# A change to a kernel

A Trainium2 kernel in Tile. Each change is traced through the code before it is run; then its result is given, and at the end why.

## The inputs

From the reference program:

~~~python
D_MODEL = 1024
BATCH = 1
SEQ = 256
DEPTH = 2
CTX_LEN = 256
GRID_W = 64
HEAD_DIM = 64
BRANCH_W = D_MODEL // 2
ATT_HEADS = BRANCH_W // HEAD_DIM
ATT_KV_HEADS = 2
ATT_GROUP = ATT_HEADS // ATT_KV_HEADS
WINDOW = 128
BLOCK = 128
ROPE_BASE = 10000.0
NEG_INF = -1e30
RWKV_HEADS = BRANCH_W // HEAD_DIM
RWKV_W = RWKV_HEADS * HEAD_DIM
W_LORA = 64
A_LORA = 64
G_LORA = 128
DECAY_SCALE = 0.606531
GN_EPS = 64e-5
S5_W = BRANCH_W
S5_GROUP_CH = 16
S5_GROUPS = S5_W // S5_GROUP_CH
S5_STATE = 64
D_FF = 2816
FFN_RES = 0.5
N_BRANCH = 3
N_MOD = 9
ALPHA = (2.0 * DEPTH) ** 0.25
BETA = (8.0 * DEPTH) ** -0.25
LN_EPS = 1e-6
ATT_Q = ATT_HEADS * HEAD_DIM
ATT_KV = ATT_KV_HEADS * HEAD_DIM
ATT_IN = ATT_Q + 2 * ATT_KV
RWKV_IN = 3 * RWKV_W + 2 * W_LORA + A_LORA + G_LORA
N_IN = ATT_IN + RWKV_IN + S5_W + N_BRANCH * D_MODEL
F32 = jnp.float32
kernel_name = 'hybrid_dit_gqa_rwkv7_s5_block'
~~~

The reference program's inputs, by name, type and shape:

~~~text
x: float32 [1, 256, 1024]
c: float32 [1, 1024]
ctx: float32 [1, 256, 1024]
c_ctx: float32 [1024]
w_ada: float32 [2, 1024, 9216]
b_ada: float32 [2, 9216]
ln_g: float32 [2, 3, 1024]
ln_b: float32 [2, 3, 1024]
ffn_w_in: float32 [2, 2, 1024, 5632]
ffn_w_out: float32 [2, 2, 2816, 1024]
w_in: float32 [2, 1024, 6208]
attn_sink: float32 [2, 8]
rwkv_mu: float32 [2, 1856]
rwkv_w0: float32 [2, 2, 512]
rwkv_w2: float32 [2, 2, 64, 512]
rwkv_a0: float32 [2, 512]
rwkv_a2: float32 [2, 64, 512]
rwkv_g2: float32 [2, 128, 512]
rwkv_k_k: float32 [2, 512]
rwkv_k_a: float32 [2, 512]
rwkv_r_k: float32 [2, 8, 64]
rwkv_gn_g: float32 [2, 512]
rwkv_gn_b: float32 [2, 512]
s5_a_re: float32 [2, 2, 32, 64]
s5_a_im: float32 [2, 2, 32, 64]
s5_log_step: float32 [2, 2, 32]
s5_b_re: float32 [2, 32, 64, 16]
s5_b_im: float32 [2, 32, 64, 16]
s5_c_re: float32 [2, 32, 16, 64]
s5_c_im: float32 [2, 32, 16, 64]
s5_d: float32 [2, 512]
s5_glu_w: float32 [2, 512, 512]
s5_glu_b: float32 [2, 512]
branch_proj: float32 [2, 3, 512, 1024]
w_out: float32 [2, 1024, 1024]
~~~

## The kernel

This version passes the check below. Parts that the changes do not touch are left out, as marked.

~~~python
import math
from contextlib import ExitStack, nullcontext
import numpy as np
import concourse.bass as bass
import concourse.tile as tile
from concourse import mybir
from concourse._compat import with_exitstack
F32 = mybir.dt.float32
F32R = mybir.dt.float32r
AF = mybir.ActivationFunctionType
ALU = mybir.AluOpType
PSUM = bass.MemoryType.PSUM
DRAM = bass.MemoryType.DRAM
D = 1024
SEQ = 256
DEPTH = 2
# ... lines 17 to 21 left out
P = 128
HIGH = 3000
class Ctx:
    def __init__(self, ctx, tc):
        self.tc, self.nc = tc, tc.nc
        nc = self.nc
        self.cp = ctx.enter_context(tc.tile_pool(name="consts", bufs=1))
        self.up = ctx.enter_context(tc.tile_pool(name="u", bufs=16))
        self.tp = ctx.enter_context(tc.tile_pool(name="tiny", bufs=2))
        self.dp = ctx.enter_context(tc.tile_pool(name="dram", bufs=1, space=DRAM))
        self.uid = 0
        self.mm = None
    def pools(self, es, name, slots, wbufs, nacc):
        self.ps = es.enter_context(self.tc.tile_pool(name=f"ps_{name}", bufs=3, space=PSUM, reuse_waits="tile"))
        self.nacc = nacc
# ... lines 37 to 42 stand in the diff
        return self.sp.tile([P, 512], F32, name=self.n(base), tag="late", bufs=12)
    def load_x(self, src, after=None):
        nc, xt = self.nc, []
        for i in range(4):
            xt.append([self.late("x") for _ in range(2)])
            if src[i] is not None:
                for h in range(2):
                    nc.sync.dma_start(xt[i][h], src[i][:, h * 512:h * 512 + 512])
        return xt
    def uslot(self, dtype=F32R, base="u"):
        return self.up.tile([P, 512], dtype, name=self.n(base), tag="u")
    def n(self, base):
        self.uid += 1
        return f"{base}_{self.uid}"
# ... lines 57 to 63 stand in the diff
        return self.ps.tile([P, 512], F32, name=self.n("pt"), tag="pt", bufs=8 - self.nacc)
    def raw(self):
        return self.wp.tile([P, 1024], F32, name=self.n("wr"), tag="wr", bufs=self.wb[0])
    def split_w(self, raw, n=1024):
        nc = self.nc
        hi = self.wp.tile([P, 1024], F32R, name=self.n("wh"), tag="wh", bufs=self.wb[1])
        lo = self.wp.tile([P, 1024], F32R, name=self.n("wl"), tag="wl", bufs=self.wb[2])
        nc.scalar.copy(hi[:, :n], raw[:, :n])
        nc.vector.tensor_tensor(lo[:, :n], raw[:, :n], hi.bitcast(F32)[:, :n], ALU.subtract)
# ... lines 73 to 77 left out
        nc.tensor.matmul(ps, wh, xl, start=False, stop=False)
# ... lines 79 to 81 left out
    def rsqrt(self, out, var, eps):
        nc = self.nc
        shape = list(out.shape)
        t = self.tp.tile(shape, F32, name=self.n("rs"), tag="rs")
        e = self.tp.tile(shape, F32, name=self.n("re"), tag="re")
# ... lines 87 to 89 left out
def ada(k, w_ada_l, b_ada_l, cond, groups, dst, rows_dram):
    nc = k.nc
    for chunks in groups:
        ps = k.tmp()
# ... lines 94 to 99 left out
        for kk in range(8):
            ws = []
# ... lines 102 to 110 left out
        rows = k.wp.tile([P, 512], F32, name=k.n("mrow"), tag="mrow", bufs=1)
# ... lines 112 to 114 left out
        pt = k.tmp()
# ... lines 116 to 123 left out
    st = k.tp.tile([P, 2, 6], F32, name=k.n("bs"), tag="bs", bufs=4)
# ... lines 125 to 134 left out
def modulate_T(k, xt, mods, shift, scale, streams=(0, 1)):
# ... lines 136 to 168 left out
    def __init__(self, k, xt, gates, g_row, b_row, res):
        self.k, self.xt, self.gates = k, xt, gates
        self.res = res
        self.g = bcast_rows(k, g_row, "g_bc")
        self.b = bcast_rows(k, b_row, "b_bc")
        self.st = {}
# ... lines 175 to 183 left out
    def finish(self, i):
        k, nc = self.k, self.k.nc
        ag, r = ln_aggr(k, self.st[i])
        for h in range(2):
            x = self.xt[i][h]
            nc.vector.tensor_scalar(x, x, ag[:, 0:1], r, ALU.subtract, ALU.mult)
            nc.vector.tensor_tensor(x, x, self.g[h], ALU.mult)
            nc.vector.tensor_tensor(x, x, self.b[h], ALU.add)
def ffn(k, side, before, mods, mrows, base, w1, w2, g_row, b_row, u, nstream=2):
# ... lines 193 to 198 left out
        pss = []
# ... lines 200 to 209 left out
        sg = k.slot(base="sg")
# ... lines 211 to 223 left out
def down(k, r, hh, hl, w, nstream):
# ... lines 225 to 227 left out
    for half in range(2):
        accs = [k.acc() for _ in range(nt)]
        for f2 in range(nf // 2):
            raw = k.raw()
            nc.sync.dma_start(raw.rearrange("p (f n) -> p f n", f=2), wv[:, 2 * f2:2 * f2 + 2, half * 512:half * 512 + 512])
            wh, wl = k.split_w(raw)
            for i in range(nt):
                tk = slice(i * P, (i + 1) * P)
                for j in range(2):
                    f = 2 * f2 + j
                    sl = slice(j * 512, j * 512 + 512)
                    first, last = f == 0, f == nf - 1
# ... lines 240 to 249 left out
C = 64
NCH = 8
PF = dict(mu=0, w0=15, a0=23, kk=27, ka=31, rk=35, gg=39, gb=43, d=47, gl=51)
NPF = 55
def load_pf(k, l, a):
    nc = k.nc
    rows = k.tp.tile([NPF, P], F32, name=k.n("pfr"), tag="pfr", bufs=1)
# ... lines 257 to 265 left out
    pt = k.tmp()
    nc.tensor.transpose(pt[:, :NPF], rows, k.ident[:NPF, :NPF])
    pf = k.tp.tile([P, NPF + 19], F32, name=k.n("pf"), tag="pf", bufs=2)
# ... lines 269 to 273 left out
def gemm_T(k, u, w, c0, n=128, tok=512):
    nc = k.nc
    uh, ul = u
    wv = w.rearrange("(k p) n -> p k n", p=P)
    out = []
    for c in range(c0, c0 + n, P):
        raw = k.raw()
        nc.sync.dma_start(raw.rearrange("p (k n) -> p k n", k=8), wv[:, :, c:c + P])
        wh, wl = k.split_w(raw)
        ps = k.acc()
        for kk in range(8):
            sl = slice(kk * P, (kk + 1) * P)
            k.mm3(ps[:, :tok], wh[:, sl], wl[:, sl], uh[kk][:, :tok], ul[kk][:, :tok], kk == 0, kk == 7)
        out.append(ps)
# ... lines 288 to 299 stand in the diff
    return o
class Rwkv:
    def __init__(self, k, l, a, u, w_in, pf, ctx_out):
        self.k, self.l, self.a, self.u, self.w, self.pf, self.ctx_out = k, l, a, u, w_in, pf, ctx_out
        nc = k.nc
        self.ns = ns = 1 + ctx_out
        self.tok = tok = 256 * ns
        zw, = gemm_T(k, u, w_in, ATT_IN + 1536, P)
        self.wlo = shift_mix(k, zw, pf, 12, tag=("lo", 3))
        nc.scalar.activation(self.wlo, self.wlo, AF.Tanh)
        za, = gemm_T(k, u, w_in, ATT_IN + 1664, P)
        self.alo = shift_mix(k, za, pf, 13, tag=("lo", 3))
        zg, = gemm_T(k, u, w_in, ATT_IN + 1728, P, tok)
        self.glo = shift_mix(k, zg, pf, 14, ns, tag=("lo", 3))
        nc.scalar.activation(self.glo[:, :tok], self.glo[:, :tok], AF.Sigmoid)
        self.yd = k.dp.tile([512, 512], F32, name=k.n("rwy"), tag=f"rwy{l}")
    def col(self, name, i):
        c = PF[name] + i
        return self.pf[:, c:c + 1]
# ... lines 319 to 337 stand in the diff
        ss = k.tmp()
        nc.tensor.matmul(ss, k.ones_bd, sq, start=True, stop=True)
        nc.scalar.activation(sq, ss, AF.Sqrt, bias=k.eps12)
        nc.vector.reciprocal(sq, sq)
        nc.vector.tensor_tensor(kk, kk, sq, ALU.mult)
        pa = k.tmp()
# ... lines 344 to 350 stand in the diff
        yield
        t = k.s("tm", 3)
        nc.vector.scalar_tensor_tensor(t[:, :tok], r[:, :tok], self.col("rk", p), kx[:, :tok], ALU.mult, ALU.mult)
        pb = k.tmp()
        nc.tensor.matmul(pb[:, :tok], k.ones_bd, t[:, :tok], start=True, stop=True)
        bonus = k.s("bo", 2)
        nc.vector.tensor_tensor(bonus[:, :tok], pb[:, :tok], v[:, :tok], ALU.mult)
        AR, BK = [], []
        pc = k.tp.tile([P, 2, NCH], F32, name=k.n("pc"), tag="pc", bufs=2)
        ch = lambda ap: ap.rearrange("p (n c) -> p n c", c=C)
        for d in range(2):
# ... lines 362 to 374 stand in the diff
            last = cum.rearrange("p (s n c) -> p s n c", s=2, c=C)[:, :, :, C - 1]
            nc.gpsimd.tensor_copy(pc[:, d].rearrange("p (s n) -> p s n", s=2), last if d else last[:, ::-1])
            ar, bk = [None, None], [None, None]
            for st in range(2):
                if d == 0:
                    pos = slice(256, 512) if st == 0 else slice(0, 256)
                    at = pos
                else:
                    pos = slice(0, 256) if st == 0 else slice(256, 512)
                    at = slice(511, 255, -1) if st == 0 else slice(255, None, -1)
# ... lines 385 to 400 left out
    def batch(self, pr):
        k, nc = self.k, self.k.nc
        AR, BK = pr["AR"], pr["BK"]
        G = [[k.sp.tile([P, 8, 128], F32, name=k.n("G"), tag="G", bufs=4) for _ in range(2)] for _ in range(2)]
        Gv = lambda u, h: G[u // 8][h][:, u % 8]
        for st in range(2):
            gw = 128 if st or self.ctx_out else 64
# ... lines 408 to 419 left out
        for st in range(2):
# ... lines 421 to 438 left out
        for X in (X0T, X0):
# ... lines 440 to 447 left out
        for st in range(2):
            for n2 in range(2):
                z = k.s("Z", 4)
                for d in range(2):
                    pv = k.tmp()
                    for j in range(2):
                        n = 2 * n2 + j
                        tok = (0 if st else 4) + (3 - n if d else n)
# ... lines 456 to 460 left out
                    zv = z.rearrange("p (n d h c) -> p n d h c", n=2, d=2, h=2)
                    p4 = pv[:, :256].rearrange("p (n h c) -> p n h c", n=2, h=2)
                    if d:
                        vt = k.sp.tile([P, 256], F32, name=k.n("vt"), tag="vt", bufs=2)
                        nc.scalar.copy(vt.rearrange("p (h n c) -> p n h c", n=2, h=2)[0:64, :, 0], p4[0:64, :, 0])
                        nc.scalar.copy(vt.rearrange("p (h n c) -> p n h c", n=2, h=2)[64:128, :, 1], p4[64:128, :, 1])
                        pv = k.tmp()
# ... lines 468 to 490 left out
        for st in range(2):
# ... lines 492 to 512 left out
            W1 = k.s("X", 4)
            nc.vector.tensor_tensor(u8(W1), u8(ps), mb(k.m32), ALU.mult)
            ps = mm(of(W1), X1T)
            X2 = k.s("X2", 3)
            nc.vector.tensor_tensor(X2, X1T, ps, ALU.subtract)
            X2T.append(X2)
            yield
        pr.update(G=Gv, BT=BT, Z=Z, T=X2T)
# ... lines 521 to 527 stand in the diff
            for n in range(4):
                Z = pr["Z"][2 * st + n // 2].rearrange("p (n d h c) -> p n d h c", n=2, d=2, h=2)[:, n % 2]
                BT = lambda d, h: pr["BT"][st][h][:, (2 * n + d) * C:(2 * n + d) * C + C]
                u0 = 8 * st + 2 * n
                py = k.tmp()
                for d in range(2):
                    for h in range(2):
                        rows, opp = slice(64 * h, 64 * h + 64), slice(64 - 64 * h, 128 - 64 * h)
                        o_ = py[opp, d * C:(d + 1) * C]
# ... lines 537 to 540 left out
                Y = k.sp.tile([P, 128], F32, name=k.n("Y"), tag="Y", bufs=2)
# ... lines 542 to 549 left out
                for h in range(2):
                    rows = slice(64 * h, 64 * h + 64)
                    src = pu[rows, :128].rearrange("p (d c) -> p d c", d=2)
# ... lines 553 to 556 left out
                last = st == 1 and n == 3
# ... lines 558 to 572 left out
                if out:
# ... lines 574 to 582 left out
                    for d in range(2):
                        c = ((3 - n if d else n) + (0 if st else 4)) * C
                        src = po[:, d * C:(d + 1) * C]
                        if d:
                            src = src[:, ::-1]
# ... lines 588 to 593 left out
    def finish(self, pr):
        k, nc, p, n = self.k, self.k.nc, pr["p"], self.tok
        o = pr["o"]
        pm = k.tmp()
        nc.tensor.matmul(pm[:, :n], k.ones_bd, o[:, :n], start=True, stop=True)
        dv = k.s("tm", 3)
        nc.vector.scalar_tensor_tensor(dv[:, :n], pm[:, :n], -1.0 / 64, o[:, :n], ALU.mult, ALU.add)
        nc.scalar.activation(o[:, :n], dv[:, :n], AF.Square)
        pv = k.tmp()
        nc.tensor.matmul(pv[:, :n], k.ones_bd, o[:, :n], start=True, stop=True)
        nc.scalar.activation(o[:, :n], pv[:, :n], AF.Sqrt, bias=k.epsgn, scale=1.0 / 64)
        nc.vector.reciprocal(o[:, :n], o[:, :n])
        nc.vector.tensor_tensor(dv[:, :n], dv[:, :n], o[:, :n], ALU.mult)
        nc.vector.tensor_scalar(dv[:, :n], dv[:, :n], self.col("gg", p), self.col("gb", p), ALU.mult, ALU.add)
        nc.gpsimd.tensor_tensor(dv[:, :n], dv[:, :n], pr["bonus"][:, :n], ALU.add)
        lg = k.sp.tile([P, P], F32, name=k.n("lg"), tag="lg", bufs=2)
        nc.sync.dma_start(lg, self.a["rwkv_g2"][self.l][:, p * P:(p + 1) * P])
        pg = k.tmp()
        nc.tensor.matmul(pg[:, :n], lg, self.glo[:, :n], start=True, stop=True)
        nc.vector.tensor_tensor(dv[:, :n], dv[:, :n], pg[:, :n], ALU.mult)
        nc.sync.dma_start(self.yd[p * P:(p + 1) * P, :n], dv[:, :n])
# ... lines 615 to 624 stand in the diff
            yield from it
# ... lines 626 to 631 stand in the diff
    nc.scalar.copy(hi[:, :n], v[:, :n])
    nc.gpsimd.tensor_tensor(lo[:, :n], v[:, :n], hi.bitcast(F32)[:, :n], ALU.subtract)
    return hi, lo
def rwkv_consts():
    s = np.arange(128)[:, None] % 64
    t = np.arange(64)[None, :]
    gm = np.concatenate([(s < t), (s <= t)], 1)
    m16 = (s // 32 == t // 32) & (s // 16 % 2 == 1) & (t // 16 % 2 == 0)
# ... lines 640 to 645 left out
def setup_consts(k, arr, table):
    nc = k.nc
    n = arr.shape[1]
    t = k.cp.tile([P, n], F32, name="cst", tag="cst")
    nc.sync.dma_start(t, arr)
    off = 0
# ... lines 652 to 679 left out
    V = k.nc.vector
# ... lines 681 to 692 left out
def s5_tables(k, l, a, res):
    nc = k.nc
    tab = k.dp.tile([P, 32, 5, 128], F32, name=k.n("s5tab"), tag=f"s5tab{l}")
    slot = k.late
# ... lines 697 to 699 left out
    are, aim, mag, th, t1, t2, lr, li = (n6[:64, i] for i in range(8))
# ... lines 701 to 707 left out
    V, G = nc.vector, nc.gpsimd
# ... lines 709 to 742 left out
    pt = k.tmp()
# ... lines 744 to 748 left out
    pr, pi = (t[:, :288].rearrange("p (n g) -> p n g", g=32) for t in (pwr, pwi))
# ... lines 750 to 760 left out
    l8 = k.l8[l]
# ... lines 762 to 767 left out
    for x, src in enumerate((pr, pi)):
# ... lines 769 to 778 left out
    for x, src in ((Br, "s5_b_re"), (Bi, "s5_b_im")):
# ... lines 780 to 784 left out
    for src in ("s5_c_re", "s5_c_im"):
# ... lines 786 to 789 left out
        pt = k.tmp()
        for q in range(4):
            nc.tensor.transpose(pt[:, q * 128:q * 128 + 128], c4[:, q], k.ident)
        ct = slot("s5ct")
# ... lines 794 to 800 left out
    for blk in range(16):
        g0 = blk * 2
        gs = slice(g0, g0 + 2)
# ... lines 804 to 820 left out
        for gi in range(2):
# ... lines 822 to 830 left out
        for gi in range(2):
# ... lines 832 to 839 left out
        for gi in range(2):
            nc.scalar.dma_start(ed[g0 + gi], e[32 * gi:32 * gi + 16, :240])
        ws = [half("s5wi") for _ in range(2)]
# ... lines 843 to 850 left out
        pt = k.tmp()
# ... lines 852 to 859 left out
    for t in range(8):
        last = nc.sync.dma_start(tab[16 * t:16 * t + 16, :, 0, :], ed[:, :, (7 - t) * 16:(7 - t) * 16 + 128].rearrange("g c x -> c g x"))
    res.update(tab=tab, last=last)
    yield
class S5:
    def __init__(self, k, l):
        self.k, self.l = k, l
        self.ud = k.dp.tile([8, 512, 64], F32, name=k.n("s5u"), tag="s5u", bufs=1)
        self.yd = k.dp.tile([8, 512, 64], F32, name=k.n("s5y"), tag="s5y", bufs=1)
    def put_u(self, q, ps):
        k, nc = self.k, self.k.nc
# ... lines 871 to 964 stand in the diff
            for i in range(4):
                nc.tensor.matmul(ps[:, :n], gw[i][:, q * P:(q + 1) * P], ge[i][:, :n], start=(i == 0), stop=(i == 3))
            s = k.slot(base="s5sg")
            nc.scalar.activation(s[:, :n], ps[:, :n], AF.Sigmoid, bias=pf[:, PF["gl"] + q:PF["gl"] + q + 1])
            nc.vector.tensor_tensor(s[:, :n], s[:, :n], ge[q][:, :n], ALU.mult)
            out.append(s)
        return out
NEG = -8e30
def att_consts():
    d = np.arange(128)
    R = np.zeros((128, 128), np.float32)
    for m in d:
        if m % 32 < 16:
            R[m + 16, m] = -1.0
        else:
            R[m - 16, m] = 1.0
    n = 16
    inv = (np.float32(10000.0) ** (-np.arange(n, dtype=np.float32) / np.float32(n))).astype(np.float32)
    t = np.arange(SEQ)
    row, col = (t // 64).astype(np.float32), (t % 64).astype(np.float32)
    pos = np.where((d % 64 < 32)[:, None], row[None, :], col[None, :]).astype(np.float32)
    ang = (pos * inv[d % 16][:, None]).astype(np.float32)
# ... lines 987 to 1062 stand in the diff
        with k.tc.high_priority(offset=ahead):
            if next(main, StopIteration) is StopIteration:
                break
        due += ratio
        while due >= 1.0:
            due -= 1.0
# ... lines 1069 to 1075 stand in the diff
    w_in = a["w_in"][l]
# ... lines 1077 to 1121 stand in the diff
            for f2 in range(4):
                raw = k.raw()
                nc.sync.dma_start(raw.rearrange("p (k n) -> p k n", k=4), wv[:, :, f2 * 256:f2 * 256 + 256])
                wh, wl = k.split_w(raw)
                for j in range(2):
                    f = 2 * f2 + j
                    sg = k.slot(base="sg")
                    nc.scalar.dma_start(sg[:, :tok], gd[b * 8 + f, :, :tok])
                    ps = k.acc()
                    for kk in range(4):
                        sl = slice(kk * 256 + j * P, kk * 256 + j * P + P)
                        k.mm3(ps[:, :tok], wh[:, sl], wl[:, sl], parts[kk][0][:, :tok], parts[kk][1][:, :tok], kk == 0, kk == 3)
                    if not done:
                        nc.vector.tensor_tensor(m[f][:, :tok], sg[:, :tok], ps[:, :tok], ALU.mult)
                    else:
# ... lines 1137 to 1152 stand in the diff
        r = Residual(k, xt, gates, a["ln_g"][l, 1], a["ln_b"][l, 1], 1.0)
        down(k, r, [p[0] for p in parts], [p[1] for p in parts], a["w_out"][l], ns)
        u = modulate_T(k, xt, mods, 6, 7, range(ns))
        spill(xt, 2 * ns)
        return u
def full(tc, cst, acst, a, out):
    nc = tc.nc
    with ExitStack() as ctx:
        k = Ctx(ctx, tc)
        setup_consts(k, cst[0], cst[1])
        k.l8 = [k.cp.tile([P, 2, 2, 32], F32, name=f"l8_{i}", tag=f"l8_{i}") for i in range(DEPTH)]
# ... lines 1164 to 1169 left out
        mods = [k.cp.tile([P, 2, 72], F32, name=f"mods{i}", tag=f"mods{i}") for i in range(DEPTH)]
        mrows = [k.dp.tile([2, 9 * D], F32, name=f"mrows{i}", tag=f"mrows{i}") for i in range(DEPTH)]
        xd = k.dp.tile([4, P, D], F32, name="xd", tag="xd")
        k.pf = [None] * DEPTH
        tabs = [None] * DEPTH
# ... lines 1175 to 1182 left out
        def spill(xt, n):
# ... lines 1184 to 1187 left out
        for l in range(DEPTH):
            ctx_out = l < DEPTH - 1
            with ExitStack() as es:
# ... lines 1191 to 1200 left out
                def side(f):
                    next(tg, None)
                    next(ag, None)
                    next(ag, None)
                def before(l=l):
                    for _ in ag:
                        pass
                    for _ in tg:
                        pass
                    tabs[l] = res["tab"]
                    with tc.issue_after(getattr(res["last"], "ins", res["last"])):
                        return k.load_x(xdram if l else xin)
# ... lines 1213 to 1221 stand in the diff
                def side(f):
                    next(ag, None)
                    next(ag, None)
                def before(l=l):
                    for _ in ag:
                        pass
                    return k.load_x(src)
                xt = ffn(k, side, before, mods[l], mrows[l], 6, a["ffn_w_in"][l, 1], a["ffn_w_out"][l, 1], a["ln_g"][l, 2], a["ln_b"][l, 2], u, 1 + ctx_out)
                if ctx_out:
# ... lines 1231 to 1254 left out
        tables.append((put(name, arr), [(n, p.shape[1]) for n, p in parts]))
# ... lines 1256 to 1260 left out
~~~

## The check

Each version is built for the chip and then run in the instruction-level simulator with its race detector on. The run must end, and the outputs must be finite and agree with the reference within bounds. A version can fail by a data race, a semaphore race, a deadlock, NaN or inf, wrong values, a read of memory that it has not written, or a refusal by the build. The simulator fills memory that was never written with NaN and refuses most reads of bytes that still belong to an earlier tile. Tile gives a tile its slot at its first write; tiles of one tag take their slots in the order in which the code first writes them, while other ready work may be reordered; a deadlock over slots is found when the kernel is built.

## Change 1, to the kernel above

~~~diff
--- before.py
+++ after.py
@@ -37,6 +37,8 @@
         self.sp = es.enter_context(self.tc.tile_pool(name=f"s_{name}", bufs=slots, reuse_waits="tile"))
         self.wp = es.enter_context(self.tc.tile_pool(name=f"w_{name}", bufs=2, reuse_waits="tile"))
         self.wb = wbufs
+    def q(self, tag, bufs):
+        return self.qp.tile([P, 512], F32, name=self.n(tag), tag=tag, bufs=bufs)
     def s(self, tag, bufs, dtype=F32):
         return self.sp.tile([P, 512], dtype, name=self.n(tag), tag=tag, bufs=bufs)
     def late(self, base):
@@ -57,7 +59,7 @@
     def slot(self, dtype=F32, base="s"):
         return self.sp.tile([P, 512], dtype, name=self.n(base), tag="s")
     def big(self, n, base):
-        return self.sp.tile([P, n], F32, name=self.n(base), tag=f"{base}", bufs=2)
+        return self.qp.tile([P, n], F32, name=self.n(base), tag=base, bufs=1)
     def acc(self):
         return self.ps.tile([P, 512], F32, name=self.n("acc"), tag="acc", bufs=self.nacc)
     def tmp(self):
@@ -288,12 +290,12 @@
     return out
 def shift_mix(k, ps, pf, row, ns=2, tag=None):
     nc = k.nc
-    zm = k.sp.tile([P, 2, 258], F32, name=k.n("zm"), tag="zm", bufs=2)
+    zm = k.qp.tile([P, 2, 258], F32, name=k.n("zm"), tag="zm", bufs=2)
     nc.gpsimd.memset(zm[:, :, 0:1], 0.0)
     nc.gpsimd.memset(zm[:, :, 257:258], 0.0)
     p2 = ps.rearrange("p (s t) -> p s t", s=2)[:, :ns]
     nc.scalar.activation(zm[:, :ns, 1:257], p2, AF.Copy, scale=pf[:, NPF + row:NPF + row + 1])
-    o = k.s(*tag)
+    o = (k.q if tag[0] == "z" else k.s)(*tag)
     o2 = o.rearrange("p (s t) -> p s t", s=2)[:, :ns]
     nc.vector.scalar_tensor_tensor(o2, p2, pf[:, row:row + 1], zm[:, :ns, 0:256], ALU.mult, ALU.add)
     nc.gpsimd.tensor_tensor(o2, o2, zm[:, :ns, 2:258], ALU.add)
@@ -319,19 +321,19 @@
     def prep(self, p, res):
         k, nc, pf, tok, ns = self.k, self.k.nc, self.pf, self.tok, self.ns
         cs = slice(p * P, (p + 1) * P)
-        lw = k.sp.tile([P, 2, P], F32, name=k.n("lw"), tag="lw", bufs=2)
+        lw = k.qp.tile([P, 2, P], F32, name=k.n("lw"), tag="lw", bufs=2)
         nc.sync.dma_start(lw[:, 0], self.a["rwkv_w2"][self.l].rearrange("d r c -> (d r) c")[:, cs])
         nc.sync.dma_start(lw[:64, 1], self.a["rwkv_a2"][self.l][:, cs])
         zk, = gemm_T(k, self.u, self.w, ATT_IN + 512 + p * P, P)
-        kx = shift_mix(k, zk, pf, 4 + p, tag=("z", 4))
+        kx = shift_mix(k, zk, pf, 4 + p, tag=("z", 2))
         yield
         zr, = gemm_T(k, self.u, self.w, ATT_IN + p * P, P, tok)
-        r = shift_mix(k, zr, pf, p, ns, tag=("z", 4))
+        r = shift_mix(k, zr, pf, p, ns, tag=("z", 2))
         yield
         zv, = gemm_T(k, self.u, self.w, ATT_IN + 1024 + p * P, P)
-        v = shift_mix(k, zv, pf, 8 + p, tag=("z", 4))
+        v = shift_mix(k, zv, pf, 8 + p, tag=("v", 2))
         yield
-        kk = k.s("kk", 2)
+        kk = k.q("kk", 2)
         nc.vector.tensor_scalar(kk, kx, self.col("kk", p), None, ALU.mult)
         sq = k.s("tm", 3)
         nc.scalar.activation(sq, kk, AF.Square)
@@ -344,7 +346,7 @@
         nc.tensor.matmul(pa, lw[:64, 1], self.alo[:64], start=True, stop=True)
         av = k.s("tm", 3)
         nc.scalar.activation(av, pa, AF.Sigmoid, bias=self.col("a0", p))
-        b = k.s("kk", 2)
+        b = k.q("kk", 2)
         nc.gpsimd.tensor_tensor(b, kk, av, ALU.mult)
         nc.vector.tensor_scalar(av, av, self.col("ka", p), pf[:, NPF + 15 + p:NPF + 16 + p], ALU.mult, ALU.add)
         nc.vector.tensor_tensor(kx, kx, av, ALU.mult)
@@ -362,13 +364,13 @@
             pw = k.tmp()
             hs = slice(64 * d, 64 * d + 64)
             nc.tensor.matmul(pw, lw[hs, 0], self.wlo[hs], start=True, stop=True)
-            sg = k.s("dc", 4)
+            sg = k.q("dc", 4)
             nc.scalar.activation(sg, pw, AF.Sigmoid, bias=self.col("w0", 4 * d + p))
-            cum = k.s("dc", 4)
+            cum = k.q("dc", 4)
             rev = slice(None, None, -1) if d else slice(None)
             nc.vector.tensor_tensor_scan(cum, k.scanmask, sg[:, rev], 0.0, ALU.mult, ALU.add)
             nc.gpsimd.tensor_tensor(sg[:, rev], cum, sg[:, rev], ALU.subtract)
-            pex, pin = k.s("dc", 4), k.s("dc", 4)
+            pex, pin = k.q("dc", 4), k.q("dc", 4)
             nc.scalar.activation(pex, sg[:, rev], AF.Exp, scale=-DECAY)
             nc.scalar.activation(pin, cum, AF.Exp, scale=DECAY)
             nc.scalar.activation(cum, cum, AF.Exp, scale=-DECAY)
@@ -521,7 +523,7 @@
     def chain(self, pr):
         k, nc = self.k, self.k.nc
         AR, G = pr["AR"], pr["G"]
-        o = pr["o"] = k.s("o", 2)
+        o = pr["o"] = k.s("o", 1)
         S = None
         for st in range(2):
             out = st == 1 or self.ctx_out
@@ -615,10 +617,10 @@
     def run(self):
         pr = {}
         yield from self.prep(0, pr)
-        for p in range(4):
+        for p in range(3):
             yield from self.batch(pr)
             nxt = {}
-            it = self.prep(p + 1, nxt) if p < 3 else iter(())
+            it = self.prep(p + 1, nxt)
             for _ in self.chain(pr):
                 next(it, None)
                 yield
@@ -626,6 +628,12 @@
             self.finish(pr)
             yield
             pr = nxt
+        self.pr = pr
+    def last(self):
+        yield from self.batch(self.pr)
+        yield from self.chain(self.pr)
+        self.finish(self.pr)
+        yield
 def split_slot(k, v, n=512):
     nc = k.nc
     hi, lo = k.uslot(), k.uslot()
@@ -871,94 +879,98 @@
         s = k.s("st", 3)
         nc.scalar.copy(s.rearrange("p (t j) -> p t j", t=8), ps.rearrange("p (j t) -> p t j", t=8))
         nc.sync.dma_start(self.ud[:, q * 128:q * 128 + 128, :].rearrange("t p j -> p t j"), s.rearrange("p (t j) -> p t j", t=8))
-    def states(self, tab):
+    def drive(self, tab):
         k, nc = self.k, self.k.nc
         U = k.big(2048, "s5U")
-        u3 = U.rearrange("p (g j) -> p g j", j=64)
+        self.u3 = u3 = U.rearrange("p (g j) -> p g j", j=64)
         for t in range(8):
             (nc.sync if t % 2 else nc.scalar).dma_start(
                 u3[16 * t:16 * t + 16], self.ud[t].rearrange("(g c) j -> c g j", c=16))
-        X = k.big(4096, "s5X")
-        x4 = X.rearrange("p (x g j) -> p x g j", x=2, j=64)
+        self.X = k.big(4096, "s5X")
+        self.x4 = self.X.rearrange("p (x g j) -> p x g j", x=2, j=64)
         for blk in range(4):
-            w = [k.slot(base="s5w") for _ in range(4)]
-            pss = []
+            gs = slice(blk * 8, blk * 8 + 8)
             for x in range(2):
+                w = k.raw()
+                nc.sync.dma_start(w.rearrange("p (g c) -> p g c", g=8), tab[:, gs, 1 + x, :])
                 ps = k.tmp()
-                pss.append(ps)
-            for hb in range(2):
-                gs = slice(blk * 8 + hb * 4, blk * 8 + hb * 4 + 4)
-                for x in range(2):
-                    nc.sync.dma_start(w[hb * 2 + x].rearrange("p (g c) -> p g c", g=4), tab[:, gs, 1 + x, :])
-                for gi in range(4):
-                    g = blk * 8 + hb * 4 + gi
-                    col = (hb * 4 + gi) * 64
+                for gi in range(8):
+                    g = blk * 8 + gi
                     fw = u3[:, g].rearrange("p (s j) -> p s j", s=2)[:, ::-1, :]
                     bw = u3[:, g, ::-1]
-                    for x in range(2):
-                        wx = w[hb * 2 + x][:, gi * 128:gi * 128 + 128]
-                        nc.tensor.matmul(pss[x][0:64, col:col + 64].rearrange("p (s j) -> p s j", s=2), wx[:, 0:64], fw, start=True, stop=True)
-                        nc.tensor.matmul(pss[x][64:128, col:col + 64], wx[:, 64:128], bw, start=True, stop=True)
-            for x in range(2):
-                nc.scalar.copy(x4[:, x, blk * 8:blk * 8 + 8, :], pss[x].rearrange("p (g j) -> p g j", j=64))
+                    wx, col = w[:, gi * 128:gi * 128 + 128], gi * 64
+                    nc.tensor.matmul(ps[0:64, col:col + 64].rearrange("p (s j) -> p s j", s=2), wx[:, 0:64], fw, start=True, stop=True)
+                    nc.tensor.matmul(ps[64:128, col:col + 64], wx[:, 64:128], bw, start=True, stop=True)
+                nc.scalar.copy(self.x4[:, x, gs, :], ps.rearrange("p (g j) -> p g j", j=64))
+                yield
+    def states(self):
+        k, V, x4 = self.k, self.k.nc.vector, self.x4
         l8 = k.l8[self.l]
         for i in range(1, 64):
-            t = k.wp.tile([P, 2, 2, 32], F32, name=k.n("s5st"), tag="s5st", bufs=2)
-            G = nc.vector
-            G.tensor_tensor(t[:, 0], x4[:, :, :, i - 1], l8[:, 0], ALU.mult)
-            G.tensor_tensor(t[:, 1], x4[:, ::-1, :, i - 1], l8[:, 1], ALU.mult)
-            G.tensor_tensor(x4[:, :, :, i], x4[:, :, :, i], t[:, 0], ALU.add)
-            G.tensor_tensor(x4[:, :, :, i], x4[:, :, :, i], t[:, 1], ALU.add)
-        N = k.big(4096, "s5X")
-        n4 = N.rearrange("p (x g j) -> p x g j", x=2, j=64)
+            t = k.s("st", 3)[:, :128].rearrange("p (o x g) -> p o x g", o=2, x=2)
+            V.tensor_tensor(t[:, 0], x4[:, :, :, i - 1], l8[:, 0], ALU.mult)
+            V.tensor_tensor(t[:, 1], x4[:, ::-1, :, i - 1], l8[:, 1], ALU.mult)
+            V.tensor_tensor(x4[:, :, :, i], x4[:, :, :, i], t[:, 0], ALU.add)
+            V.tensor_tensor(x4[:, :, :, i], x4[:, :, :, i], t[:, 1], ALU.add)
+            yield
+        self.n4 = []
         f, b = slice(0, 64), slice(64, 128)
-        nc.scalar.copy(n4[f, :, :, 0:32], x4[f, :, :, 31:63])
-        nc.scalar.copy(n4[f, :, :, 33:64], x4[f, :, :, 0:31])
-        nc.vector.memset(n4[f, :, :, 32:33], 0.0)
-        nc.vector.tensor_copy(n4[b, :, :, 0:63], x4[b, :, :, 62::-1])
-        nc.vector.memset(n4[b, :, :, 63:64], 0.0)
-        self.u3, self.n4 = u3, n4
-    def output(self, tab, a, pf, ctx_out):
-        k, nc, l = self.k, self.k.nc, self.l
-        u3, n4 = self.u3, self.n4
-        Y = k.big(2048, "s5U")
+        for blk in range(4):
+            tag = "wh" if blk < 2 else "wl"
+            n4 = k.wp.tile([P, 1024], F32, name=k.n("s5N"), tag=tag, bufs=k.wb[1 + blk // 2]).rearrange("p (x g j) -> p x g j", x=2, j=64)
+            x = x4[:, :, blk * 8:blk * 8 + 8]
+            k.nc.scalar.copy(n4[f, :, :, 0:32], x[f, :, :, 31:63])
+            k.nc.scalar.copy(n4[f, :, :, 33:64], x[f, :, :, 0:31])
+            k.nc.gpsimd.memset(n4[f, :, :, 32:33], 0.0)
+            k.nc.gpsimd.tensor_copy(n4[b, :, :, 0:63], x[b, :, :, 62::-1])
+            k.nc.gpsimd.memset(n4[b, :, :, 63:64], 0.0)
+            self.n4.append(n4)
+        yield
+    def read(self, tab):
+        k, nc = self.k, self.k.nc
+        Y = self.X[:, :2048]
+        for blk in range(4):
+            gs = slice(blk * 8, blk * 8 + 8)
+            w = []
+            for i in (0, 3, 4):
+                w.append(k.raw())
+                nc.sync.dma_start(w[-1].rearrange("p (g c) -> p g c", g=8), tab[:, gs, i, :])
+            ps = k.tmp()
+            for gi in range(8):
+                o = ps[:, gi * 64:gi * 64 + 64]
+                ws = [t[:, gi * 128:gi * 128 + 128] for t in w]
+                nc.tensor.matmul(o, ws[0], self.u3[:, blk * 8 + gi], start=True, stop=False)
+                nc.tensor.matmul(o, ws[1], self.n4[blk][:, 0, gi], start=False, stop=False)
+                nc.tensor.matmul(o, ws[2], self.n4[blk][:, 1, gi], start=False, stop=True)
+            nc.scalar.copy(Y[:, blk * 512:blk * 512 + 512], ps)
+            yield
         y3 = Y.rearrange("p (g j) -> p g j", j=64)
-        for blk in range(4):
-            ps = k.tmp()
-            for hb in range(2):
-                gs = slice(blk * 8 + hb * 4, blk * 8 + hb * 4 + 4)
-                w = [k.slot(base="s5w") for _ in range(3)]
-                for x, i in ((0, 0), (1, 3), (2, 4)):
-                    nc.sync.dma_start(w[x].rearrange("p (g c) -> p g c", g=4), tab[:, gs, i, :])
-                for gi in range(4):
-                    g = blk * 8 + hb * 4 + gi
-                    o = ps[:, (hb * 4 + gi) * 64:(hb * 4 + gi) * 64 + 64]
-                    ws = [t[:, gi * 128:gi * 128 + 128] for t in w]
-                    nc.tensor.matmul(o, ws[0], u3[:, g], start=True, stop=False)
-                    nc.tensor.matmul(o, ws[1], n4[:, 0, g], start=False, stop=False)
-                    nc.tensor.matmul(o, ws[2], n4[:, 1, g], start=False, stop=True)
-            nc.vector.tensor_copy(Y[:, blk * 512:blk * 512 + 512], ps)
         for t in range(8):
             (nc.sync if t % 2 else nc.scalar).dma_start(
                 self.yd[t].rearrange("(g c) j -> c g j", c=16), y3[16 * t:16 * t + 16])
-        gw = []
-        for q in range(4):
-            t = k.slot(base="s5gw")
-            nc.scalar.dma_start(t, a["s5_glu_w"][l][q * P:(q + 1) * P])
-            gw.append(t)
+        yield
+    def gelu(self, pf):
+        k, nc = self.k, self.k.nc
         ge = []
         for q in range(4):
             yq, uq = k.slot(base="s5yq"), k.slot(base="s5uq")
             qs = slice(q * 128, q * 128 + 128)
             t3 = lambda x: x.rearrange("p (t j) -> p t j", t=8)
+            nc.sync.dma_start(t3(uq), self.ud[:, qs].rearrange("t p j -> p t j"))
             nc.sync.dma_start(t3(yq), self.yd[:, qs].rearrange("t p j -> p t j"))
-            nc.sync.dma_start(t3(uq), self.ud[:, qs].rearrange("t p j -> p t j"))
             d = pf[:, PF["d"] + q:PF["d"] + q + 1]
             nc.vector.scalar_tensor_tensor(yq, uq, d, yq, ALU.mult, ALU.add)
             g = k.slot(base="s5g")
             nc.scalar.activation(g.rearrange("p (j t) -> p t j", t=8), t3(yq), AF.Gelu_apprx_tanh)
             ge.append(g)
-        n = 512 if ctx_out else 256
+        return ge
+    def glu(self, a, pf, ge, n):
+        k, nc, l = self.k, self.k.nc, self.l
+        gw = []
+        for q in range(4):
+            t = k.slot(base="s5gw")
+            nc.sync.dma_start(t, a["s5_glu_w"][l][q * P:(q + 1) * P])
+            gw.append(t)
         out = []
         for q in range(4):
             ps = k.tmp()
@@ -987,76 +999,91 @@
     q, kk = np.arange(128)[:, None], np.arange(128)[None, :]
     m0 = np.where(kk + 128 - q <= 128, 0.0, NEG)
     m1 = np.where(q + 128 - kk <= 128, 0.0, NEG)
-    return [("rot", R), ("cos", np.cos(ang)), ("sin", np.sin(ang)), ("am0", m0), ("am1", m1)]
+    return [("cos", np.cos(ang)), ("sin", np.sin(ang)), ("rot", R), ("am0", m0), ("am1", m1)]
 class Attention:
-    def __init__(self, k, l, a, zd, cst, ctx_out):
-        nc = k.nc
-        self.k, self.ctx_out = k, ctx_out
-        self.nsk = k.tp.tile([P, 8], F32, name=k.n("nsk"), tag="nsk")
-        nc.scalar.dma_start(self.nsk, a["attn_sink"][l].rearrange("(o h) -> o h", o=1).broadcast_to([P, 8]))
-        self.sk = k.tp.tile([P, 8], F32, name=k.n("sk"), tag="sk")
-        nc.vector.tensor_copy(self.sk, self.nsk)
-        nc.vector.tensor_scalar(self.nsk, self.nsk, -1.0, None, ALU.mult)
-        self.z = []
-        for i in range(6):
-            t = k.slot(base="attz")
-            n = 256 if (i < 4 and not ctx_out) else 512
-            nc.sync.dma_start(t[:, :n], zd[i * P:(i + 1) * P, :n])
-            self.z.append(t)
-        for i in range(5):
-            q = self.z[i][:, :256]
-            pr = k.tmp()
-            nc.tensor.matmul(pr[:, :256], cst["rot"], q, start=True, stop=True)
-            t = k.slot(base="rope")
-            nc.vector.tensor_tensor(t[:, :256], pr[:, :256], cst["sin"], ALU.mult)
-            nc.gpsimd.tensor_tensor(q, q, cst["cos"], ALU.mult)
-            nc.gpsimd.tensor_tensor(q, q, t[:, :256], ALU.add)
-        self.ks = k.slot(base="ks")
-        nc.sync.dma_start(self.ks[0:64], self.z[4][64:128])
-        nc.sync.dma_start(self.ks[64:128], self.z[4][0:64])
+    def __init__(self, k, l, a, zd, acst, ctx_out):
+        self.k, self.l, self.a, self.zd, self.acst, self.ctx_out = k, l, a, zd, acst, ctx_out
+        self.yd = k.dp.tile([512, 512], F32, name=k.n("atty"), tag=f"atty{l}")
+    def load(self, i, n=512):
+        t = self.k.uslot(F32, "attz")
+        self.k.nc.sync.dma_start(t[:, :n], self.zd[i * P:(i + 1) * P, :n])
+        return t
+    def rope(self, t):
+        k, nc, cst = self.k, self.k.nc, self.cst
+        q = t[:, :256]
+        pr = k.tmp()
+        nc.tensor.matmul(pr[:, :256], cst["rot"], q, start=True, stop=True)
+        s = k.uslot(F32, "rope")
+        nc.vector.tensor_tensor(s[:, :256], pr[:, :256], cst["sin"], ALU.mult)
+        nc.gpsimd.tensor_tensor(q, q, cst["cos"], ALU.mult)
+        nc.gpsimd.tensor_tensor(q, q, s[:, :256], ALU.add)
+    def run(self):
+        k, nc, ctx_out, l, a = self.k, self.k.nc, self.ctx_out, self.l, self.a
+        self.cst = cst = {}
+        ct = [k.uslot(F32, "attc") for _ in range(2)]
+        for c, t in ((0, ct[0]), (512, ct[1])):
+            w = min(512, self.acst[0].shape[1] - c)
+            nc.scalar.dma_start(t[:, :w], self.acst[0][:, c:c + w])
+        off = 0
+        for name, w in self.acst[1]:
+            cst[name] = ct[off // 512][:, off % 512:off % 512 + w]
+            off += w
+        key, vz = self.load(4), self.load(5)
+        nsk = k.tp.tile([P, 8], F32, name=k.n("nsk"), tag="nsk")
+        nc.scalar.dma_start(nsk, a["attn_sink"][l].rearrange("(o h) -> o h", o=1).broadcast_to([P, 8]))
+        sk = k.tp.tile([P, 8], F32, name=k.n("sk"), tag="sk")
+        nc.vector.tensor_copy(sk, nsk)
+        nc.vector.tensor_scalar(nsk, nsk, -1.0, None, ALU.mult)
+        self.rope(key)
+        ks = k.uslot(F32, "ks")
+        nc.sync.dma_start(ks[0:64], key[64:128])
+        nc.sync.dma_start(ks[64:128], key[0:64])
         pv = k.tmp()
         for b in range(4):
-            nc.tensor.transpose(pv[:, b * P:(b + 1) * P], self.z[5][:, b * P:(b + 1) * P], k.ident)
-        self.v = k.slot(base="vt")
-        nc.scalar.copy(self.v, pv)
-        self.am = (cst["am0"], cst["am1"])
-    def pair(self, p):
-        k, nc = self.k, self.k.nc
-        nq = 4 if self.ctx_out else 2
-        kv = p // 2
-        py = k.acc()
-        for h in range(2):
-            rows = slice(64 * h, 64 * h + 64)
-            head = 2 * p + h
-            key = self.z[4] if kv == h else self.ks
-            for qt in range(nq):
-                k0, nk = (0, 512) if qt < 2 else (256, 256)
-                ps = k.tmp()
-                nc.tensor.matmul(ps[:, :nk], self.z[p][rows, qt * P:(qt + 1) * P], key[rows, k0:k0 + nk], start=True, stop=True)
-                if qt < 2:
-                    c = slice(128, 256) if qt == 0 else slice(0, 128)
-                    nc.vector.tensor_tensor(ps[:, c], ps[:, c], self.am[qt], ALU.add)
-                st = k.tp.tile([P, 4], F32, name=k.n("ast"), tag="ast", bufs=4)
-                nc.vector.reduce_max(st[:, 0:1], ps[:, :nk], mybir.AxisListType.X)
-                nc.vector.tensor_scalar(st[:, 1:2], st[:, 0:1], -0.125, self.nsk[:, head:head + 1], ALU.mult, ALU.min)
-                pt = k.slot(base="ap")
-                nc.scalar.activation(pt[:, :nk], ps[:, :nk], AF.Exp, bias=st[:, 1:2], scale=0.125, accum_out=st[:, 2:3])
-                nc.scalar.activation(st[:, 3:4], self.sk[:, head:head + 1], AF.Exp, bias=st[:, 1:2])
-                nc.vector.tensor_tensor(st[:, 2:3], st[:, 2:3], st[:, 3:4], ALU.add)
-                nc.vector.reciprocal(st[:, 2:3], st[:, 2:3])
-                nc.vector.tensor_scalar(pt[:, :nk], pt[:, :nk], st[:, 2:3], None, ALU.mult)
-                pT = k.tmp()
-                nb = nk // P
-                for b in range(nb):
-                    nc.tensor.transpose(pT[:, b * P:(b + 1) * P], pt[:, b * P:(b + 1) * P], k.ident)
-                tT = k.slot(base="apT")
-                nc.scalar.copy(tT[:, :nk], pT[:, :nk])
-                for b in range(nb):
-                    nc.tensor.matmul(py[rows, qt * P:(qt + 1) * P], self.v[:, (k0 // P + b) * P + 64 * kv:(k0 // P + b) * P + 64 * kv + 64],
-                                     tT[:, b * P:(b + 1) * P], start=(b == 0), stop=(b == nb - 1))
-        y = k.slot(base="ay")
-        nc.vector.tensor_copy(y[:, :nq * P], py[:, :nq * P])
-        return y
+            nc.tensor.transpose(pv[:, b * P:(b + 1) * P], vz[:, b * P:(b + 1) * P], k.ident)
+        v = k.uslot(F32, "vt")
+        nc.scalar.copy(v, pv)
+        yield
+        nq = 4 if ctx_out else 2
+        for p in range(4):
+            q = self.load(p, nq * P)
+            self.rope(q)
+            kv = p // 2
+            py = k.acc()
+            for h in range(2):
+                rows = slice(64 * h, 64 * h + 64)
+                head = 2 * p + h
+                kt = key if kv == h else ks
+                for qt in range(nq):
+                    k0, nk = (0, 512) if qt < 2 else (256, 256)
+                    ps = k.tmp()
+                    nc.tensor.matmul(ps[:, :nk], q[rows, qt * P:(qt + 1) * P], kt[rows, k0:k0 + nk], start=True, stop=True)
+                    if qt < 2:
+                        c = slice(128, 256) if qt == 0 else slice(0, 128)
+                        nc.vector.tensor_tensor(ps[:, c], ps[:, c], cst[f"am{qt}"], ALU.add)
+                    st = k.tp.tile([P, 4], F32, name=k.n("ast"), tag="ast", bufs=4)
+                    nc.vector.reduce_max(st[:, 0:1], ps[:, :nk], mybir.AxisListType.X)
+                    nc.vector.tensor_scalar(st[:, 1:2], st[:, 0:1], -0.125, nsk[:, head:head + 1], ALU.mult, ALU.min)
+                    pt = k.uslot(F32, "ap")
+                    nc.scalar.activation(pt[:, :nk], ps[:, :nk], AF.Exp, bias=st[:, 1:2], scale=0.125, accum_out=st[:, 2:3])
+                    nc.scalar.activation(st[:, 3:4], sk[:, head:head + 1], AF.Exp, bias=st[:, 1:2])
+                    nc.vector.tensor_tensor(st[:, 2:3], st[:, 2:3], st[:, 3:4], ALU.add)
+                    nc.vector.reciprocal(st[:, 2:3], st[:, 2:3])
+                    nc.vector.tensor_scalar(pt[:, :nk], pt[:, :nk], st[:, 2:3], None, ALU.mult)
+                    pT = k.tmp()
+                    nb = nk // P
+                    for b in range(nb):
+                        nc.tensor.transpose(pT[:, b * P:(b + 1) * P], pt[:, b * P:(b + 1) * P], k.ident)
+                    tT = k.uslot(F32, "apT")
+                    nc.scalar.copy(tT[:, :nk], pT[:, :nk])
+                    for b in range(nb):
+                        nc.tensor.matmul(py[rows, qt * P:(qt + 1) * P], v[:, (k0 // P + b) * P + 64 * kv:(k0 // P + b) * P + 64 * kv + 64],
+                                         tT[:, b * P:(b + 1) * P], start=(b == 0), stop=(b == nb - 1))
+                    yield
+            y = k.uslot(F32, "ay")
+            nc.vector.tensor_copy(y[:, :nq * P], py[:, :nq * P])
+            nc.sync.dma_start(self.yd[p * P:(p + 1) * P, :nq * P], y[:, :nq * P])
+            yield
 def weave(k, main, filler, ratio, ahead=HIGH):
     due = 0.0
     while True:
@@ -1069,7 +1096,7 @@
             next(filler, None)
     for _ in filler:
         pass
-def mixer(k, l, a, u, ctx_out):
+def mixer(k, l, a, u, acst, tab, ctx_out):
     nc, tc = k.nc, k.tc
     ns = 1 + ctx_out
     tok = 256 * ns
@@ -1077,45 +1104,60 @@
     zd = k.dp.tile([768, 512], F32, name=k.n("zatt"), tag=f"zatt{l}")
     gd = k.dp.tile([24, P, 512], F32, name=k.n("gates"), tag=f"gates{l}")
     s5 = S5(k, l)
+    att = Attention(k, l, a, zd, acst, ctx_out)
     pf = k.pf[l]
+    def rest():
+        for i in range(6):
+            n = tok if i < 4 else 512
+            ps, = gemm_T(k, u, w_in, i * P, P, n)
+            t = k.s("st", 3)
+            nc.vector.tensor_copy(t[:, :n], ps[:, :n])
+            nc.sync.dma_start(zd[i * P:(i + 1) * P, :n], t[:, :n])
+            yield
+        for q in range(4):
+            ps, = gemm_T(k, u, w_in, 2624 + q * P)
+            s5.put_u(q, ps)
+            yield
+        for i in range(24):
+            ps, = gemm_T(k, u, w_in, 3136 + i * P, P, tok)
+            t = k.s("st", 3)
+            nc.scalar.activation(t[:, :tok], ps[:, :tok], AF.Sigmoid)
+            nc.sync.dma_start(gd[i, :, :tok], t[:, :tok])
+            yield
+    def branches():
+        yield from s5.drive(tab)
+        st = s5.states()
+        for _ in att.run():
+            next(st, None)
+            next(st, None)
+            yield
+        yield from st
+        yield from s5.read(tab)
     with ExitStack() as es:
         k.pools(es, f"mixa{l}", 1, (2, 2, 2), 2)
-        def rest():
-            for i in range(6):
-                n = tok if i < 4 else 512
-                ps, = gemm_T(k, u, w_in, i * P, P, n)
-                t = k.s("st", 3)
-                nc.vector.tensor_copy(t[:, :n], ps[:, :n])
-                nc.sync.dma_start(zd[i * P:(i + 1) * P, :n], t[:, :n])
-                yield
-            for q in range(4):
-                ps, = gemm_T(k, u, w_in, 2624 + q * P)
-                s5.put_u(q, ps)
-                yield
-            for i in range(24):
-                ps, = gemm_T(k, u, w_in, 3136 + i * P, P, tok)
-                t = k.s("st", 3)
-                nc.scalar.activation(t[:, :tok], ps[:, :tok], AF.Sigmoid)
-                nc.sync.dma_start(gd[i, :, :tok], t[:, :tok])
-                yield
-        rw = Rwkv(k, l, a, u, w_in, pf, ctx_out)
-        weave(k, rw.run(), rest(), 0.5)
-    return rw, s5, zd, gd
-def merge(k, l, a, src, mods, mrows, acst, tab, rw, s5, zd, gd, ctx_out, spill):
+        with tc.tile_pool(name=f"prep{l}", bufs=1, reuse_waits="tile") as k.qp:
+            rw = Rwkv(k, l, a, u, w_in, pf, ctx_out)
+            weave(k, rw.run(), rest(), W1)
+        with tc.tile_pool(name=f"s5p{l}", bufs=1, reuse_waits="tile") as k.qp:
+            weave(k, rw.last(), branches(), W2)
+    return rw, s5, att, gd
+W1, W2 = 0.55, 6.0
+def merge(k, l, a, src, mods, mrows, rw, s5, att, gd, ctx_out, spill):
     nc = k.nc
     ns = 1 + ctx_out
     tok = 256 * ns
     pf = k.pf[l]
     with ExitStack() as es:
-        k.pools(es, f"mixb{l}", 29, (2, 2, 2), 4)
-        cst, off = {}, 0
-        ct = k.sp.tile([P, acst[0].shape[1]], F32, name=k.n("attc"), tag="attc", bufs=1)
-        nc.sync.dma_start(ct, acst[0])
-        for name, w in acst[1]:
-            cst[name] = ct[:, off:off + w]
-            off += w
+        k.pools(es, f"mixb{l}", 40, (2, 2, 2), 4)
         m = [k.slot(base="m") for _ in range(8)]
         done = []
+        def load(yd):
+            out = []
+            for p in range(4):
+                t = k.slot(base="y")
+                nc.sync.dma_start(t[:, :tok], yd[p * P:(p + 1) * P, :tok])
+                out.append(t)
+            return out
         def branch(b, y):
             parts = [split_slot(k, t, tok) for t in y]
             wv = a["branch_proj"][l, b].rearrange("(k p) n -> p k n", p=P)
@@ -1137,16 +1179,12 @@
                         nc.vector.tensor_tensor(sg[:, :tok], sg[:, :tok], ps[:, :tok], ALU.mult)
                         nc.gpsimd.tensor_tensor(m[f][:, :tok], m[f][:, :tok], sg[:, :tok], ALU.add)
             done.append(b)
-        s5.states(tab)
-        att = Attention(k, l, a, zd, cst, ctx_out)
-        branch(0, [att.pair(p) for p in range(4)])
-        ry = []
-        for p in range(4):
-            t = k.slot(base="ry")
-            nc.sync.dma_start(t[:, :tok], rw.yd[p * P:(p + 1) * P, :tok])
-            ry.append(t)
-        branch(1, ry)
-        branch(2, s5.output(tab, a, pf, ctx_out))
+        ya = load(att.yd)
+        ge = s5.gelu(pf)
+        branch(0, ya)
+        yr = load(rw.yd)
+        branch(2, s5.glu(a, pf, ge, tok))
+        branch(1, yr)
         parts = [split_slot(k, t, tok) for t in m]
         gates = [bcast_rows(k, mrows[s, 5 * D:6 * D], "gate") for s in range(ns)]
         xt = k.load_x(src)
@@ -1213,9 +1251,9 @@
                 xt = ffn(k, side, before, mods[l], mrows[l], 0, a["ffn_w_in"][l, 0], a["ffn_w_out"][l, 0], a["ln_g"][l, 0], a["ln_b"][l, 0], u, 2)
                 u = modulate_T(k, xt, mods[l], 3, 4)
                 spill(xt, 4 if ctx_out else 2)
-            mid = mixer(k, l, a, u, ctx_out)
+            mid = mixer(k, l, a, u, acst, tabs[l], ctx_out)
             src = [xdram[i] if i < 2 or ctx_out else None for i in range(4)]
-            u = merge(k, l, a, src, mods[l], mrows[l], acst, tabs[l], *mid, ctx_out, spill)
+            u = merge(k, l, a, src, mods[l], mrows[l], *mid, ctx_out, spill)
             with ExitStack() as es:
                 k.pools(es, f"ffb{l}", 46, FB, 5)
                 ag = ada_all(1, [A_, B_, C_, D_, E_]) if l == 0 else iter(())
~~~

### Trace

1. The diff, hunk by hunk.
 - `q()` and `big` allocate from `k.qp`; `big` goes to `bufs=1`.
 - `shift_mix`: `zm` moves to `qp`; tag "z" goes to `qp`, other tags to `k.s`.
 - `prep`: `lw`, `kk`, `dc` move to `qp`; "z" has 2 buffers; `v` gets its own tag "v" with 2.
 - `chain`: "o" goes from 2 buffers to 1.
 - `run` makes three trips and stores `self.pr`; `last()` handles p=3.
 - S5: `states`/`output` become `drive`, `states`, `read`, `gelu`, `glu`. Tables go through `k.raw()`, `n4` through tags "wh"/"wl", `t` through "st", and `Y` aliases `X`.
 - Attention: becomes a generator on `uslot` tiles, with output to DRAM `atty{l}`; the constants are reordered.
 - `mixer`: two `qp` pools under one `mixa` pool. `merge`: 40 slots, loads from DRAM, branch order 0, 2, 1. Calls are adapted.

2. Does `v` survive the close of the prep pool? `k.q if tag[0] == "z" else k.s` sends ("v", 2) to `sp`, and `bonus` is `k.s("bo", 2)`. G, Z and the X tiles are created in `batch` through `sp` or `k.s`. Where AR and BK are allocated is not printed, and this diff does not touch those lines.

3. Slots of "z" at 2: prep(0) writes kx, then r. prep(1) writes its kx during chain(0), after prep(0) has ended, so both slots come free from instructions already in the stream. "o" at 1: `finish(pr)` for p precedes `chain` for p+1, and `last()` runs after the third `finish`. Both tags have room.

4. Space in `mixa`, bytes per partition. Removed from `sp`: z 8192, kk 4096, dc 8192, one o 2048, zm 2·2080=4160 (2064 padded to a multiple of 32), lw 2048; total 28736. Added to `sp`: v 4096. The nested pool is the larger of prep (4096+4096+8192+4160+2048=22592) and s5p (8192+16384=24576). That gives 28672 added against 28736 removed. In `merge`, the slots grow by 11·2048=22528, while s5U (16384), s5X (32768) and attc (3584) leave. No growth in either pool.

5. Constants for attention: cos 256, sin 256, rot 128, am0 128, am1 128, total 896. ct[0] loads columns 0:512 and ct[1] loads 384 columns. Offsets: cos 0, sin 256, rot at 512 → ct[1][0:128], am0 at 128:256, am1 at 256:384. No entry straddles the two tiles, and every read is of loaded columns.

6. Tag "u" with 16 slots: the mixer's `u` occupies slots read only by `gemm_T` in prep, `Rwkv.__init__` and `rest()`. All of these are traced in the first `weave`, which exhausts its filler. In phase two the long-lived tiles are 2 ct, key, vz until transposed, ks and v. Transient ones are q, rope, pt, tT and y. This is under 16 with slots taken from a free pool, so attention can proceed.

7. `drive`, first trip: blk=0, x=0. `w = k.raw()` is [P,1024] = 8 groups × 128 columns, matching `tab[:, 0:8, 1, :]`. `ps` takes 8·64=512 columns, one bank. Only one raw is live at a time; x=1 takes the second slot and blk=1, x=0 reuses the first after 16 matmuls already traced. Last trip: gs=24:32, `u3[:, 31]` in range. With "wr" at 2 buffers this flows.

8. `states`: `t` is 128 columns as [2,2,32]. Trips i=1, i=32 and i=63 read column i-1 and write column i. "st" has 3 slots and each `t` dies within its trip. `n4`: four tiles of 2·8·64=1024 columns; blk 0,1 on "wh", 2,3 on "wl", with `k.wb[1]` and `k.wb[2]` both 2. They stay live until `read`. Does anything request "wh"/"wl" meanwhile? `last()` has no `gemm_T` and the attention has no `split_w`, so four tiles fit four slots. Column coverage: forward half 0:32, 33:64 and 32; backward half 0:63 and 63. Complete.

9. `read`, blk=0: `for i in (0, 3, 4): w.append(k.raw())` with a DMA into each. The slot count is `bufs=self.wb[0]`, and the pool is opened by the unchanged `k.pools(es, f"mixa{l}", 1, (2, 2, 2), 2)`, so "wr" has 2 slots. Are three raws live together? The tiles, called R0, R3, R4, are consumed per gi:
 - `matmul(o, ws[0], ..., start=True)` reads R0,
 - `ws[1]` reads R3,
 - `ws[2]` reads R4.
 R0 is released only after the gi=7 matmul on ws[0], R3 only after the gi=7 matmul on ws[1]. R4's first write needs one of those slots. The gi=0 matmul on ws[2] needs R4's DMA and stands ahead of gi=1 in TensorE order, on the same PSUM tile `ps`. Cycle: R4 load → release of R0 → gi=7 on ws[0] → gi=0 on ws[2] → R4 load.

10. Could reordering of ready work open the cycle? It would need the seven `ws[0]` matmuls of gi=1 to gi=7, columns 64:128 through 448:512 of one bank, to be hoisted above gi=0's second matmul. They share one PSUM bank, where TensorE pairs are kept in queue order. If the hoist happened anyway, the Trainium skill's PSUM page says a start matmul clears the written bits of the whole 2 KiB bank on its quadrants. gi=1's start would then make gi=0's later accumulation overwrite its partial sum, giving wrong values. Neither order yields a correct run, and the ordered one has no free slot.

11. Could some other size hold for "wr" here? `self.wb = wbufs` is set once per `pools` call. `mixa` is the pool live during `weave(k, rw.last(), branches(), W2)`, and `branches()` ends in `yield from s5.read(tab)`. The removed `output` took its three tiles from `k.slot`, which had 29 slots. The count of 3 against 2 stands.

12. `Y = self.X[:, :2048]`: the n4 copies read X earlier and the copies into Y are tracked on the same tile, so the overwrite waits for them.

13. `merge`: slots live at `glu` are m 8, ge 4, yr 4, gw 4, out 4 = 24 of 40. `load(att.yd)` reads :tok, and `nq * P` equals tok (512 or 256). Branch order 0, 2, 1 only reorders a sum; `gd[b * 8 + f]` follows b. Nothing is unwritten.

14. Weighing: the remaining rearrangements close on their counts. Step 9 is met on the first block of `read` in layer 0, whatever the timing. A slot cycle is found while the kernel is scheduled at build, before any value is computed. Wrong values would need a reordering that the shared bank makes unlikely. Forecast: a deadlock over the two "wr" slots.

Verdict before the run: it deadlocks (chance of passing: 4 in 100).

### Result

The version deadlocked.

~~~text
DeadlockException: Deadlock detected!
Tile re_2412_11989 (needed by I-11991, InstMemset from kernel.py::90) is waiting for a slot of tag 're' of pool 'tiny' (bufs=2); all of that tag's slots are held by re_2402_11953, re_2407_11971.
Tile wr_2119_10587 (needed by I-10588, InstDMACopy from kernel.py::937) is waiting for a slot of tag 'wr' of pool 'w_mixa0' (bufs=2); all of that tag's slots are held by wr_2117_10583, wr_2118_10585.
If the tiles on a line above must be live at the same time, raise bufs= for their tag or give some of them another tag.
  line 1295, in kernel: with _tile.TileContext(nc) as tc:
~~~

## Trying a fix

Step 9 found this fault: `wr_2117_10583` and `wr_2118_10585`, the holders in `w_mixa0`, are its R0 and R3, and `wr_2119_10587`, waiting at I-10588, is its R4. The `tiny` line about `re` carries later numbers and is likely work stalled behind the same cycle.

~~~diff
--- before.py
+++ after.py
@@ -934,5 +934,5 @@
             w = []
             for i in (0, 3, 4):
-                w.append(k.raw())
+                w.append(k.raw() if i else self.X[:, 2048 + blk % 2 * 1024:3072 + blk % 2 * 1024])
                 nc.sync.dma_start(w[-1].rearrange("p (g c) -> p g c", g=8), tab[:, gs, i, :])
             ps = k.tmp()
~~~

Each block now takes two `wr` slots, for tables 3 and 4. Table 0 goes into columns 2048:4096 of `X`, dead once `states` has copied `n4`, in two alternating halves of 1024; `Y` keeps columns 0:2048. No space is added. The tracked accesses make the load wait for the copies and for earlier matmuls, so overwriting is safe. What remains is a later fault that the deadlock hid, such as a pool total resting on left-out lines. Chance of passing: 77 in 100.

The patched version passed the check.

The run confirms that the slots of "wr" suffice once table 0 has another home, and that the pools fit; it was not run on a chip. The patch cures the fault. Eight-group loads, block outputs and aliased `Y` all stay. Given up is that table 0's loads can no longer start before the `n4` copies from `X`. That the `re` line was a mere consequence fits the pass.

## Why change 1 failed

The deciding rule, that three tiles live together need three slots of their tag, follows from the code, and the message agrees with it. In `read`, every `gi` up to 7 reads `ws[0]`, `ws[1]` and `ws[2]`, so no entry of `w` can be released early. Before the change the three table tiles came from `k.slot` in a pool of 29 slots, and four groups were loaded at a time.

On a chip. The build stops while the instructions are being ordered, so no program exists and nothing reaches a chip.

The trace in hindsight. The forecast was right: step 9 decided it, and step 11 confirmed the count. One detail of step 6 is false: the `gemm_T` calls of `Rwkv.__init__` are traced when `rw = Rwkv(...)` is built, before the first `weave` and not in it. Its conclusion stands, since those reads still precede the second phase. Step 10 leans on the shared bank to keep the matmuls in order, but Tile adds nothing there beyond queue order; the run shows that no hoist opened the cycle. Step 10 also names the wrong place for the hoist: R3 already has its slot, so the seven `ws[0]` matmuls of gi=1 to gi=7 would only have to pass the third matmul of gi=0, the one on `ws[2]`. The start of gi=1 would still clear the bits before that matmul, so the step's conclusion stands. Recounted: 28736 bytes removed against 4096 + 24576 = 28672 added; constants 256 + 256 + 128 + 128 + 128 = 896; 24 live slots in `glu`. The result settles step 14's choice of failure; the wait in pool 'tiny' was not foreseen. Step 2 noted that the allocation of AR and BK is not printed; the pass of the patched version shows no harm there. The wrong values of step 10 under a hoisted order were not run. No second fault showed.

To carry over. When loads move to another allocator, count how many of its tiles one loop body keeps live together and compare with that tag's `bufs` in the pool open at that point. A list filled by several allocations of one tag needs a slot for every entry when the last entry is needed before any earlier entry can be released.
